# A change to a kernel

A Trainium2 kernel in raw Bass. Each change is traced through the code before it is run; then its result is given, and at the end why.

## The inputs

From the reference program:

~~~python
D_MODEL = 1024
BATCH = 1
SEQ = 1024
DEPTH = 2
DEC_BATCH = 1
DEC_SEQ = 32
PAST_LEN = 2048
CHUNK = 64
HEAD_DIM = 64
A_HEADS = 6
A_KV_HEADS = 2
A_GROUP = A_HEADS // A_KV_HEADS
WINDOW = 128
A_PAST_CHUNKS = WINDOW // CHUNK
B_HEADS = 5
B_PAST_CHUNKS = 8
B_REACH = B_PAST_CHUNKS * CHUNK
B_MAX_REL = 256
B_REL_SIZE = B_MAX_REL + CHUNK
C_HEADS = 5
C_QBLOCK = 128
FORGET_BIAS = 3.0
T5_BUCKETS = 32
T5_MAX_DIST = 128
D_FF = 4 * D_MODEL
ALPHA = (2 * DEPTH) ** 0.25
BETA = (8 * DEPTH) ** -0.25
LN_EPS = 1e-5
RMS_EPS = 1e-6
A_Q_W = A_HEADS * HEAD_DIM
A_KV_W = A_KV_HEADS * HEAD_DIM
B_W = B_HEADS * HEAD_DIM
C_W = C_HEADS * HEAD_DIM
IN_SIZES = (A_Q_W, A_KV_W, A_KV_W, B_W, B_W, B_W, C_W, C_W, C_W, C_HEADS)
IN_W = sum(IN_SIZES)
IN_SPLITS = tuple(sum(IN_SIZES[: i + 1]) for i in range(len(IN_SIZES) - 1))
kernel_name = "hybrid_streaming_encoder_step"
_drawn_inputs = setup_inputs
def setup_inputs(seed: int = 0) -> dict:
    key = jax.random.key(seed)
    ks = jax.random.split(key, 32)
    f32 = jnp.float32
    def nrm(k, shape, s=1.0):
        return s * jax.random.normal(k, shape, f32)
    la = min(WINDOW, PAST_LEN)
    lb = min(B_REACH, PAST_LEN)
    return {
        "x_prompt": nrm(ks[0], (BATCH, SEQ, D_MODEL)),
        "x_sample": nrm(ks[1], (DEC_BATCH, DEC_SEQ, D_MODEL)),
        "cache_a_k": nrm(ks[2], (DEPTH, DEC_BATCH, la, A_KV_HEADS, HEAD_DIM)),
        "cache_a_v": nrm(ks[3], (DEPTH, DEC_BATCH, la, A_KV_HEADS, HEAD_DIM)),
        "cache_b_k": nrm(ks[4], (DEPTH, DEC_BATCH, lb, B_HEADS, HEAD_DIM)),
        "cache_b_v": nrm(ks[5], (DEPTH, DEC_BATCH, lb, B_HEADS, HEAD_DIM)),
        "cache_c_k": nrm(ks[6], (DEPTH, DEC_BATCH, PAST_LEN, C_HEADS, HEAD_DIM)),
        "cache_c_v": nrm(ks[7], (DEPTH, DEC_BATCH, PAST_LEN, C_HEADS, HEAD_DIM)),
        "cache_c_lf": jax.nn.log_sigmoid(nrm(ks[8], (DEPTH, DEC_BATCH, PAST_LEN, C_HEADS)) + FORGET_BIAS),
        "c_prompt": nrm(ks[9], (BATCH, D_MODEL)),
        "c_sample": nrm(ks[10], (DEC_BATCH, D_MODEL)),
        "w_ada": nrm(ks[11], (DEPTH, D_MODEL, 6 * D_MODEL), D_MODEL ** -0.5),
        "b_ada": nrm(ks[12], (DEPTH, 6 * D_MODEL), 0.02),
        "w_in": nrm(ks[13], (DEPTH, D_MODEL, IN_W), D_MODEL ** -0.5),
        "a_sink": nrm(ks[14], (DEPTH, A_HEADS), 0.5),
        "t5_table": nrm(ks[15], (T5_BUCKETS, A_HEADS), 0.5),
        "b_rel": nrm(ks[16], (DEPTH, B_HEADS, B_REL_SIZE), 0.5),
        "b_f": FORGET_BIAS + nrm(ks[17], (DEPTH, C_HEADS), 0.5),
        "g_out": 1.0 + nrm(ks[18], (DEPTH, D_MODEL), 0.05),
        "w_out": nrm(ks[19], (DEPTH, D_MODEL, D_MODEL), BETA * D_MODEL ** -0.5),
        "ln1_g": 1.0 + nrm(ks[20], (DEPTH, D_MODEL), 0.05),
        "ln1_b": nrm(ks[21], (DEPTH, D_MODEL), 0.02),
        "w1": nrm(ks[22], (DEPTH, D_MODEL, D_FF), D_MODEL ** -0.5),
        "w2": nrm(ks[23], (DEPTH, D_FF, D_MODEL), BETA * D_FF ** -0.5),
        "ln2_g": 1.0 + nrm(ks[24], (DEPTH, D_MODEL), 0.05),
        "ln2_b": nrm(ks[25], (DEPTH, D_MODEL), 0.02),
    }
def setup_inputs(seed=0):
    import zlib
    import numpy as np
    out = dict(_drawn_inputs(seed))
    spreads = {}
    factors = {'cache_c_lf': 4.447, 'a_sink': 8.0, 'g_out': 3.925}
    for name, (base, spread) in spreads.items():
        noise = np.random.default_rng([zlib.crc32(name.encode()), seed]).standard_normal(out[name].shape)
        drawn = base * np.exp(spread * noise) if base else spread * noise
        out[name] = jnp.asarray(drawn.astype(out[name].dtype))
    for name, factor in factors.items():
        out[name] = (out[name] * factor).astype(out[name].dtype)
    return out
~~~

## The kernel

This version passes the check below. Parts that the changes do not touch are left out, as marked.

~~~python
import math
from contextlib import ExitStack
import numpy as np
import concourse.bass as bass
from concourse import mybir
F32 = mybir.dt.float32
F32R = mybir.dt.float32r
ALU = mybir.AluOpType
ACT = mybir.ActivationFunctionType
AX_X = mybir.AxisListType.X
P = 128
D = 1024
KT = D // P
DEPTH = 2
SEQ, DEC = 1024, 32
PAST = 2048
T = SEQ + DEC
NPT = SEQ // P
NTT = NPT + 1
NB = 352
HD = 64
AH, AKV, BH, CH = 6, 2, 5, 5
WIN, REACH = 128, 512
ALPHA = float((2 * DEPTH) ** 0.25)
LN_EPS, RMS_EPS = 1e-5, 1e-6
QSCALE = HD ** -0.5
MASKED = -1.0e30
IN_CH, OUT_CH = 10, 4
# ... lines 29 to 36 left out
CW = 2048
# ... lines 38 to 41 left out
VW = KT * VC
FROWS, CROWS = NTT * 5, PAST // P * 5
EXT_A, EXT_B = 2 * P + 127, 5 * P + 127
def rows_of(t):
    return P if t < NPT else DEC
def build(nc, io):
# ... lines 48 to 54 left out
    scr_x1 = nc.dram_tensor("x_between_norms", [T, D], F32, kind="Internal").ap()
    scr_a = nc.dram_tensor("scr_bias_a", [AH, P * EXT_A], F32, kind="Internal").ap()
    scr_b = nc.dram_tensor("scr_bias_b", [DEPTH * BH, P * EXT_B], F32, kind="Internal").ap()
# ... lines 58 to 65 left out
    def at(name, off, shape, dt=F32):
        assert sbase + off + size(shape) <= limit, (name, sbase + off + size(shape), limit)
        return nc.alloc_sbuf_tensor_at(name, shape, dt, offset=sbase + off)
    with ExitStack() as ctx:
        def sem(name):
            return ctx.enter_context(nc.semaphore(name))
# ... lines 72 to 76 left out
        ident = keep("ident", [P, P])
        causal = keep("causal", [P, P])
        one = keep("one", [CROWS, 1])
        eps = keep("ln_eps", [P, 1])
# ... lines 81 to 84 left out
        mods = keep("mods", [P, 48, 2])
# ... lines 86 to 93 left out
        mvb = keep("tile_mean_var", [P, NTT, 2])
        rsb = keep("tile_rsqrt", [P, 5, 3 * NTT])
        mx = keep("row_max", [P, 4, 6])
        fig = at("row_figures", pos[0], [P, 7, NTT])
# ... lines 98 to 101 left out
        W0 = pos[0]
        WB = 4 * VW
        raw = [at(f"w_raw{s}", W0 + s * WB, [P, VW]) for s in range(2)]
        w_hi = [at(f"w_hi{s}", W0 + (2 + s) * WB, [P, VW], F32R) for s in range(2)]
        w_lo = [at(f"w_lo{s}", W0 + (4 + s) * WB, [P, VW], F32R) for s in range(2)]
        U0 = W0 + 6 * WB
        Q0 = U0 + 67584
# ... lines 109 to 119 left out
        row_junk = at("row_products", W0 + WB, [P, D])
        gate_s = at("gate_sample", W0 + WB + 4096, [DEC, D])
        gate_p = at("gate_prompt", Q0 + 86016, [P, D])
        wo_hi = w_hi + [at(f"w_out_hi{s}", Q0 + 8192 + 16384 * s, [P, CW], F32R) for s in range(2)]
        wo_lo = w_lo + [at(f"w_out_lo{s}", Q0 + 16384 + 16384 * s, [P, CW], F32R) for s in range(2)]
# ... lines 125 to 130 stand in the diff
        KS0 = V0 + (size([P, NTT, VF]) + 31) // 32 * 32
        k_st = at("k_stage", KS0, [P, KVW])
# ... lines 133 to 140 left out
        ln_g = at("ln_gain", Q0 + 77824, [P, D])
        ln_b = at("ln_bias", Q0 + 81920, [P, D])
# ... lines 143 to 182 left out
        psum = ctx.enter_context(nc.psum_tensor("psum", [P, 8, 512], F32))
        lin = [psum[:, 0:3, 0:NB], psum[:, 3:6, 0:NB]]
        wide = [psum[:, 2 * i:2 * i + 2, :].rearrange("p a b -> p (a b)") for i in range(4)]
        tr2 = [w.rearrange("p (b c) -> p b c", c=P) for w in wide]
        all_sems = []
        def S(name):
            s = sem(name)
            all_sems.append(s)
            return s
# ... lines 192 to 194 left out
        class Own:
            def __init__(self, eng, own):
                self.eng, self.own, self.count, self.last = eng, own, counts, None
            def did(self, ins, s=None):
                s = self.own if s is None else s
                ins.then_inc(s, 1)
                self.count[id(s)] = self.count.get(id(s), 0) + 1
                self.last = (s, self.count[id(s)])
            def settle(self):
                self.eng.wait_ge(*self.last)
# ... lines 205 to 208 left out
        row_x = [sem(f"x_rows_loaded{t}") for t in range(NTT)]
# ... lines 210 to 226 left out
        def sp_conditions(sp, stage, l, first=0, last=None):
# ... lines 228 to 249 left out
        raw_in = [S("weights_loaded0"), S("weights_loaded1")]
        raw_free, w_ready, w_used, pool_step = S("raw_free"), S("weights_split"), S("split_free"), S("pool_steps")
# ... lines 252 to 296 left out
        def pool_weights(pool, first, count):
            if first < IN_CH:
                for n in range(first, first + count):
                    pool_split(pool, n, n % 2)
            else:
                pairs(pool, first, count, lambda n, s: pool_split(pool, n, s))
# ... lines 303 to 311 left out
        def tile_stats(own, x, t, done=None):
            r, s = rows_of(t), t % 2
            for h in range(2):
                own.did(own.eng.bn_stats(stats[0:r, s, h, :], x[:, 512 * h:512 * h + 512]))
            own.settle()
            own.did(own.eng.bn_aggr(mvb[0:r, t, :], stats[0:r, s, :, :].rearrange("p a b -> p (a b)")), done)
# ... lines 318 to 342 left out
        def turned_feed(pe, use, depth, turn_tiles=None):
# ... lines 344 to 359 left out
        def turned_project(pe, use, n, s, done):
            def depth(k):
                if k == 0:
                    pe.wait_ge(w_ready, n + 1)
                for m in range(2):
                    c = 256 * k + P * m
                    for b in range(3):
                        for w, a in ((w_hi, u_hi), (w_lo, u_hi), (w_hi, u_lo)):
                            mm = pe.matmul(lin[m][:, b, :], w[s][:, c:c + P], a[:, k, b * NB:(b + 1) * NB],
                                           start=(k == 0 and w is w_hi and a is u_hi), stop=(k == KT - 1 and a is u_lo))
                    if k == KT - 1:
                        mm.then_inc(done, 1)
            turned_feed(pe, use, depth)
        def read_turned_rows(act, use, scale, shift, between=None):
            base = (KT + 1) * use
            for k in range(KT):
                act.wait_ge(t_turned, base + k + 2)
                if k >= 1:
                    act.wait_ge(t_lo, base + k)
                if shift is None:
                    act.activation(turned[k % 2][:], wide[3], ACT.Copy, scale=scale[:, k:k + 1]).then_inc(t_read, 1)
                else:
                    act.activation(turned[k % 2][:], wide[3], ACT.Identity, bias=mods[:, shift + k, 0:1],
                                   scale=mods[:, scale + k, 0:1]).then_inc(t_read, 1)
                if between is not None:
                    between(k)
# ... lines 386 to 414 left out
        t_turned, t_read, t_lo = S("rows_turned"), S("turned_rows_read"), S("turned_rows_low")
        r_var, r_log, r_root, dve_step = S("rows_var"), S("rows_log"), S("rows_root"), S("dve_steps")
# ... lines 417 to 443 left out
        f_mm, f_ev = S("f_out_done"), S("f_out_read")
        f_rms_act = S("f_normed_act")
        f_figures, f_rms_bc, f_sq = S("f_figures"), S("f_normed_bc"), S("f_squares")
        f_rms = S("f_normed")
        f_ln, f_gp, f_gate = S("f_ln_loaded"), S("f_gate_rows"), S("f_gate_read")
# ... lines 449 to 455 stand in the diff
        heads = []
# ... lines 457 to 462 left out
        def row_count(t, l, n):
            return 16 * (3 * l + 2 + n if t < NPT else 2 * l + 1 + n)
        GROUPS = ((0, 384), (384, 320), (704, 320))
        span = {"a": 2, "b": 5, "c": NPT}
        def load_bias(sp, l, hn):
            g, h = heads[hn][0:2]
            if g == "a":
                dst, src = bias_h[hn % 2][:, 0:2 * P], bass.AP(scr_a.tensor, h * P * EXT_A + 127,
                                                               [[EXT_A - 1, P], [1, 2 * P]])
            elif g == "b":
                dst, src = bias_h[hn % 2][:, 0:5 * P], bass.AP(scr_b.tensor, (l * BH + h) * (P * EXT_B) + 127,
                                                               [[EXT_B - 1, P], [1, 5 * P]])
            else:
                if h == 0:
                    sp.wait_ge(b_fout, 32)
                dst, src = bias_h[hn % 2][:].rearrange("p (i t) -> p i t", t=P), \
                    bass.AP(scr_f.tensor, h * P, [[0, P], [CH * P, NPT], [1, P]])
            sp.dma_start(dst, src).then_inc(d_bias[hn % 2], 16)
# ... lines 481 to 496 left out
        def sp_chunks(sp, l, first=0, last=None):
# ... lines 498 to 533 left out
        def begin_dve(dve, l):
            own = Own(dve, dve_step)
            figures_begin(own)
            for t in range(NTT):
                dve.wait_ge(row_x[t], 16)
# ... lines 539 to 549 left out
            dve.wait_ge(ada_mm, sum(ADA_PE[:l + 1]))
# ... lines 551 to 558 left out
        def chain_stores(sp, u, dst, first, last):
            for t in range(first, last):
                if t < NPT:
# ... lines 562 to 573 stand in the diff
                x = x_all[:, t, :]
                pool.wait_ge(f_yn, NPT * u + t + 1)
                own.did(pool.tensor_tensor(x, x, ln_g[:], ALU.mult))
                own.settle()
                own.did(pool.tensor_tensor(x, x, ln_b[:], ALU.add), f_x1)
        def chain_act(act, u, junk_rows, final):
            own = Own(act, act_step)
            def roots(n):
                t = min(n, NPT)
                r = rows_of(t)
                act.wait_ge(f_var, (NTT + (not final)) * u + n + 1)
                own.did(act.activation(fig[0:r, 1, t:t + 1], fig[0:r, 0, t:t + 1], ACT.Ln))
                own.settle()
                own.did(act.activation(fig[0:r, 2, t:t + 1], fig[0:r, 1, t:t + 1], ACT.Exp, scale=-0.5), f_root)
# ... lines 588 to 591 left out
            def norm(t, done):
                x = x_all[:, t, :]
                own.did(act.activation(x, x, ACT.Identity, bias=fig[:, 3, t:t + 1], scale=fig[:, 4, t:t + 1]), done)
            def second_sums(t):
                x = x_all[:, t, :]
                act.wait_ge(f_x1, NPT * u + t + 1)
                own.settle()
                own.did(act.activation(junk_rows[:], x, ACT.Copy, accum_out=fig[:, 5, t:t + 1]))
                own.settle()
                own.did(act.activation(fig[:, 6, t:t + 1], fig[:, 5, t:t + 1], ACT.Copy, scale=-1.0 / D))
                own.settle()
                own.did(act.activation(junk_rows[:], x, ACT.Square, bias=fig[:, 6, t:t + 1], accum_out=fig[:, 0, t:t + 1]))
                own.settle()
# ... lines 605 to 619 left out
        def chain_dve(own, u, rows, loaded, gate, after_sums, final):
            dve = own.eng
            def sum_rows(t):
                r = rows_of(t)
                out, x = wide[t % 3][0:r, :], x_all[0:r, t, :]
                if gate is not None and t == NPT:
                    dve.wait_ge(f_gate, 2)
                dve.wait_ge(f_mm, NTT * u + t + 1)
                dve.wait_ge(row_x[t], row_count(t, *loaded))
                if gate is not None:
                    own.did(dve.tensor_tensor(out, out, gate(t), ALU.mult))
                    own.settle()
                own.did(dve.scalar_tensor_tensor(x, rows[0:r, t, :], ALPHA, out, ALU.mult, ALU.add), f_ev)
                own.settle()
                first_figures(t)
            def first_figures(t):
                r = rows_of(t)
                tile_stats(own, x_all[0:r, t, :], t)
                own.settle()
                own.did(dve.tensor_scalar(fig[0:r, 0, t:t + 1], mvb[0:r, t, 1:2], LN_EPS, None, ALU.add), f_var)
            def refine(t, minus_mean, done):
                r = rows_of(t)
                v, r0, shift, scale = (fig[0:r, i, t:t + 1] for i in (0, 2, 3, 4))
# ... lines 643 to 648 left out
                if minus_mean is None:
                    ins = dve.scalar_tensor_tensor(shift, mvb[0:r, t, 0:1], -1.0, scale, ALU.mult, ALU.mult)
                else:
                    ins = dve.tensor_tensor(shift, minus_mean, scale, ALU.mult)
                own.did(ins, done)
            def second(t):
                dve.wait_ge(f_sum, NPT * u + t + 1)
                own.did(dve.tensor_scalar(fig[:, 0, t:t + 1], fig[:, 0, t:t + 1], 1.0 / D, LN_EPS, ALU.mult, ALU.add))
                own.settle()
                refine(t, fig[:, 6, t:t + 1], f_fig2)
            def normed(t, done=None):
                r = rows_of(t)
                x = x_all[0:r, t, :]
                own.settle()
                own.did(dve.tensor_scalar(x, x, fig[0:r, 4, t:t + 1], fig[0:r, 3, t:t + 1], ALU.mult, ALU.add), done)
            roots = (NTT + (not final)) * u
            for k in range(NTT):
# ... lines 666 to 670 left out
                dve.wait_ge(f_root, roots + k + 1)
# ... lines 672 to 674 left out
            dve.wait_ge(f_ln, 32 * (u + 1))
# ... lines 676 to 678 left out
            own.did(dve.tensor_tensor(x, x, ln_b[0:DEC, :], ALU.add), f_last)
            if final:
                return
            second(NPT - 2)
            own.settle()
# ... lines 684 to 690 stand in the diff
            for t in range(NTT):
                r = rows_of(t)
                if t >= 3:
                    pe.wait_ge(f_ev, t - 2)
                for k in range(KT):
                    mm = pe.transpose(wide[t % 3][0:r, k * P:(k + 1) * P], acc[:, k, t * P:t * P + r], ident[:])
                mm.then_inc(f_mm, 1)
                between(t)
        def mlp_rows_loaded(sp, first, last):
            for t in range(first, last):
                sp.dma_start(mlp_x[0:rows_of(t), t, :], scr_x1[t * P:t * P + rows_of(t), :]).then_inc(row_x[t], 16)
        def second_norm(sp, l):
            sp.dma_start(ln_g[:], io["ln2_g"][bass.ds(l, 1), :].broadcast_to([P, D])).then_inc(f_ln, 16)
            sp.dma_start(ln_b[:], io["ln2_b"][bass.ds(l, 1), :].broadcast_to([P, D])).then_inc(f_ln, 16)
        with nc.Block() as block:
            @block.sync
            def _(sp):
# ... lines 708 to 717 left out
                for t in range(NTT):
                    sp.dma_start(x_all[0:rows_of(t), t, :], x_rows(0, t)).then_inc(row_x[t], 16)
# ... lines 720 to 784 left out
        for l in range(DEPTH):
# ... lines 786 to 1187 left out
                    def normed(hn):
                        o, s = o_h[hn % 2], hn % 2
                        pool.wait_ge(d_den, hn + 1)
                        pool.wait_ge(d_out, NPT * (hn + 1))
                        inv = rden[:, NPT * s:NPT * (s + 1)].rearrange("p (a b) -> p a b", b=1).broadcast_to([P, NPT, HD])
                        own.settle()
                        own.did(pool.tensor_tensor(o[:], o[:], inv, ALU.mult), d_norm)
                        own.settle()
# ... lines 1196 to 1434 left out
            with nc.Block() as block:
# ... lines 1436 to 1611 left out
                def _(dve):
# ... lines 1613 to 1617 left out
                    def logits(n):
# ... lines 1619 to 1623 left out
                        bias = bias_s[n % 2]
# ... lines 1625 to 1631 left out
                        for i, (c0, w) in enumerate(cs):
# ... lines 1633 to 1635 left out
                            low = mx[0:r, n % 4, i:i + 1] if len(cs) > 1 else nmx[0:r, n % 4:n % 4 + 1]
# ... lines 1637 to 1664 left out
                    for k in range(NI + 2):
# ... lines 1666 to 1668 left out
                            head_out(k - 2)
                        if k >= 3:
# ... lines 1671 to 1678 stand in the diff
            with nc.Block() as block:
                @block.sync
                def _(sp):
                    sp_weights(sp, l, IN_CH + 2, OUT_CH - 2)
# ... lines 1683 to 1696 stand in the diff
                    pool.wait_ge(f_figures, 1)
                    pool.tensor_tensor(scaled_ident[1][:], ident_rows, figure_columns(1, P), ALU.mult).then_inc(f_rms, 1)
                    for g, c0 in ((1, 640), (2, 704)):
                        x = x_all[:, 0:NPT, c0:c0 + HD]
                        pool.tensor_tensor(x, x, figure_columns(g, HD), ALU.mult).then_inc(f_rms, 1)
                    pool.tensor_tensor(scaled_ident[2][:], ident_rows, figure_columns(2, P), ALU.mult).then_inc(f_rms, 1)
# ... lines 1703 to 1712 stand in the diff
                        for k in range(KT):
# ... lines 1714 to 1724 stand in the diff
                    gate_rows(0, P, wide[0])
                    pe.wait_ge(f_rms_act, len(GROUPS))
# ... lines 1727 to 1738 left out
                    def first_three(k):
                        if k == 0:
# ... lines 1741 to 1759 stand in the diff
                    squares(act, NPT)
                    tile_roots(act, 3 * NTT, 2 - USE, r_var, r_log, r_root)
                    act.wait_ge(f_figures, 1)
                    for g, (c0, w) in enumerate(GROUPS):
                        x = x_all[0:DEC, NPT, c0:c0 + w]
                        act.activation(x, o_smp[:, c0:c0 + w], ACT.Copy, scale=rsb[0:DEC, 4, 3 * NPT + g:3 * NPT + g + 1]).then_inc(f_rms_act, 1)
                    act.wait_ge(f_gp, 1)
                    act.activation(gate_p[:], wide[0], ACT.Copy).then_inc(f_gate, 1)
                    read_turned_rows(act, 1, g_out, None)
# ... lines 1769 to 1775 stand in the diff
                    own.did(dve.memset(fig[:, 6, :], 0.0))
                    squares_bc(own, NPT)
# ... lines 1778 to 1783 left out
                    own.did(dve.tensor_scalar(squares[:, :, 1:3], squares[:, :, 1:3], 1.0 / GROUPS[1][1], RMS_EPS,
                                              ALU.mult, ALU.add), r_var)
                    refine_tiles(own, 3 * NTT, 2 - USE, r_root, f_figures)
                    own.settle()
# ... lines 1788 to 1795 stand in the diff
                def step(i, par):
                    up(i, (UP0 + 1) % 2, 2 * i + (UP0 - 1), 10 * i - 8, par, False)
                    down(i - 1, UP0 % 2, 2 * i + UP0, 10 * i - 6, 1 - par, False)
                step(1, 1)
                with eng.Fori(0, (MLP_BLK - 2) // 2) as j:
                    for r in range(2):
                        step(2 * j + (r + 2), r)
                down(MLP_BLK - 1, LASTN % 2, LASTN, 10 * MLP_BLK - 8, (MLP_BLK - 1) % 2, True)
            with nc.Block() as block:
# ... lines 1805 to 1810 stand in the diff
                    mlp_rows_loaded(sp, 0, NTT)
                    if l + 1 < DEPTH:
                        sp_chunks(sp, l + 1, 0, 3)
                @block.gpsimd
                def _(pool):
                    def low(i, m, par):
                        pool.wait_ge(h_hid, 2 * i + (m + 1))
                        pool.tensor_tensor(h_lo[par][:, m, :], h_r[m][:], h_hi[par][:, m, :].bitcast(F32),
                                           ALU.subtract).then_inc(h_rdy, 1)
                    def up(i, s, n, g, par, first):
                        if not first:
                            pool_split(pool, n + 1, 1 - s)
                        low(i, 0, par)
                        if first:
                            low(i, 1, par)
                    def down(i, s, n, g, par, last):
# ... lines 1827 to 1840 stand in the diff
                            pe.wait_ge(h_ev[m], 5 * i - 3)
                            three_pass(pe, lin[m], s, [256 * k + P * m for k in range(KT)], u_hi, u_lo).then_inc(h_mm, 1)
                    def down(i, s, n, g, par, last):
                        pe.wait_ge(w_ready, n + 1)
                        pe.wait_ge(h_rdy, 2 * i + 2)
                        for m in range(KT):
                            pe.wait_ge(h_ev[m % 2], 5 * i + (2 + m // 2 + (not last)))
                            three_pass(pe, lin[m % 2], s, [D * k + P * m for k in range(2)], h_hi[par], h_lo[par])\
                                .then_inc(h_mm, 1)
                    mlp(pe, up, down)
                @block.scalar
                def _(act):
# ... lines 1853 to 1859 stand in the diff
                                act.wait_ge(h_rdy, 2 * i + (m - 1))
                            act.wait_ge(h_mm, g + (m + 1))
                            if m == 1:
                                act.sem_inc(w_used, 1)
                            act.activation(h_r[m][:].rearrange("p (b c) -> p b c", c=NB), lin[m], ACT.Relu).then_inc(h_ev[m], 1)
                            act.wait_ge(h_sqd, 2 * i + (m + 1))
                            act.activation(h_hi[par][:, m, :], h_r[m][:], ACT.Copy).then_inc(h_hid, 1)
                    mlp(act, up, lambda *a: None)
                @block.vector
                def _(dve):
# ... lines 1870 to 1875 left out
                    def down(i, s, n, g, par, last):
                        for m in range(KT):
                            dve.wait_ge(h_mm, g + (m + 1))
                            if m == KT - 1:
                                dve.sem_inc(w_used, 1)
                            for b0, b1, c0, c1, c in ((0, 2, 0, NB, 0), (2, 3, 0, SEQ - 2 * NB, 0), (2, 3, SEQ - 2 * NB, NB, 1)):
                                a = acc[:, m, b0 * NB + c0:(b1 - 1) * NB + c1].rearrange("p (b c) -> p b c", b=b1 - b0)
                                y = lin[m % 2][:, b0:b1, c0:c1]
                                if isinstance(i, int) and i == 0:
                                    ins = dve.tensor_scalar(a, y, mods[:, 40 + m, c:c + 1], None, ALU.mult)
# ... lines 1886 to 1893 stand in the diff
            numbers = sorted(s.num for s in all_sems)
            assert numbers == list(range(numbers[0], numbers[-1] + 1))
            nc.gpsimd.sem_clear(range(numbers[0], numbers[-1] + 1))
            nc.all_engine_barrier()
        with nc.Block() as block:
# ... lines 1899 to 1904 left out
            def _(pool):
                own = Own(pool, pool_row)
                pool.wait_ge(f_ln, 32)
# ... lines 1908 to 1928 left out
def t5_onehot():
    rel = np.arange(EXT_A) - 255
    half, exact = 16, 8
# ... lines 1932 to 1943 left out
def kernel(x_prompt, x_sample, cache_a_k, cache_a_v, cache_b_k, cache_b_v, cache_c_k, cache_c_v, cache_c_lf,
# ... lines 1945 to 1983 left out
    io, ins = {}, {}
    for name, a in arrays.items():
        a = np.ascontiguousarray(a)
        ins[f"in_{name}"] = a
        io[name] = nc.dram_tensor(f"in_{name}", a.shape, mybir.dt.from_np(a.dtype), kind="ExternalInput").ap()
    for name, shape in _OUT_SHAPES.items():
        io[name] = nc.dram_tensor(f"out_{name}", shape, F32, kind="ExternalOutput").ap()
# ... lines 1991 to 1997 left out
~~~

## The check

Each version is built for the chip and then run in the instruction-level simulator with its race detector on. The run must end, and the outputs must be finite and agree with the reference within bounds. A version can fail by a data race, a semaphore race, a deadlock, NaN or inf, wrong values, a read of memory that it has not written, or a refusal by the build. The simulator fills memory that was never written with NaN and refuses most reads of bytes that still belong to an earlier tile.

## Change 1, to the kernel above

~~~diff
--- before.py
+++ after.py
@@ -125,6 +125,9 @@
         x_all = at("row_tiles", Q0 + 40960, [P, NTT, D])
         u_hi = at("u_hi", U0, [P, KT, T], F32R)
         u_lo = at("u_lo", U0 + 33792, [P, KT, T], F32R)
+        u_raw = at("u_rows_turned", U0 + 33792, [P, KT, T])
+        up_hi = at("w_up_hi", Q0, [P, CW], F32R)
+        up_lo = at("w_up_lo", W0, [P, CW], F32R)
         qk = at("qk_t", Q0, [P, Q_TILES + K_TILES, T])
         V0 = Q0 + (Q_TILES + K_TILES) * T * 4
         v_tok = at("v_rows", V0, [P, NTT, VF])
@@ -449,7 +452,8 @@
         f_var, f_root, f_fig, f_yn, f_x1, f_sum, f_xn = (S("f_variances"), S("f_roots"), S("f_row_figures"), S("f_sum_normed"),
                                                          S("f_x1"), S("f_second_sums"), S("f_x1_normed"))
         f_fig2, f_last = S("f_second_figures"), S("f_sample_x1")
-        f_st = [S(f"rows_stored{i}") for i in range(4)]
+        u_half, f_xs = S("u_half_read_vector"), S("f_sample_normed")
+        f_st = [S(f"rows_stored{i}") for i in range(4)] + [S("sample_rows_stored")]
         act_step, pool_row = S("act_steps"), S("pool_rows")
         h_mm, h_ev = S("h_tile_done"), [S("h_tile_read0"), S("h_tile_read1")]
         h_sqd, h_hid, h_rdy = S("h_squared"), S("h_high"), S("h_ready")
@@ -562,12 +566,12 @@
                     sp.wait_ge(f_x1, NPT * u + t + 1)
                 else:
                     sp.wait_ge(f_last, u + 1)
-                sp.dma_start(dst(t), x_all[0:rows_of(t), t, :]).then_inc(f_st[t % 4], 16)
+                sp.dma_start(dst(t), x_all[0:rows_of(t), t, :]).then_inc(f_st[t % 4 if t < NPT else 4], 16)
         def stored(t, u):
-            return 16 * ((3 if t % 4 == 0 else 2) * u + t // 4 + 1)
+            return 16 * (2 * u + t // 4 + 1) if t < NPT else 16 * (u + 1)
         def chain_stored(sp, uses):
-            for i in range(4):
-                sp.wait_ge(f_st[i], 16 * uses * (3 if i == 0 else 2))
+            for i in range(5):
+                sp.wait_ge(f_st[i], 16 * uses * (2 if i < 4 else 1))
         def chain_pool(own, u, first, last):
             pool = own.eng
             for t in range(first, last):
@@ -684,7 +688,7 @@
             first_figures(t)
             dve.wait_ge(f_root, roots + NTT + 1)
             refine(t, None, None)
-            dve.wait_ge(f_st[0], stored(NPT, u))
+            dve.wait_ge(f_st[4], stored(NPT, u))
             normed(t, f_xn)
             second(NPT - 1)
         def rows_back(pe, between):
@@ -1671,8 +1675,195 @@
                             squares_bc(own, k - 3)
             UP0 = IN_CH + OUT_CH
             USE = min(l, 1)
-            def bank_pair(t):
-                return wide[t % 3]
+            FED = 2 * (KT + 1)
+            ROWS = (0, 1, NPT) + tuple(range(2, NPT))
+            def bank_pair(p):
+                return wide[p % 3]
+            def turned_halves(p):
+                return (2, 5) if p == NPT - 1 else (6, 7)
+            def first_up(pe, b):
+                for m in range(2):
+                    for k in range(KT):
+                        c = 256 * k + P * m
+                        for w, a in ((up_hi, u_hi), (up_lo, u_hi), (up_hi, u_lo)):
+                            mm = pe.matmul(lin[m][:, b, :], w[:, c:c + P], a[:, k, b * NB:(b + 1) * NB],
+                                           start=(k == 0 and w is up_hi and a is u_hi), stop=(k == KT - 1 and a is u_lo))
+                    if b == 2:
+                        mm.then_inc(h_mm, 1)
+            VARS = (0, 1, 2, 3, NTT, 4, 5, 6, 7, 8)
+            def out_act(act, u, junk_rows):
+                own = Own(act, act_step)
+                def roots(p):
+                    t = ROWS[p] if p < NTT else NPT
+                    r = rows_of(t)
+                    act.wait_ge(f_var, (NTT + 1) * u + VARS.index(p) + 1)
+                    own.did(act.activation(fig[0:r, 1, t:t + 1], fig[0:r, 0, t:t + 1], ACT.Ln))
+                    own.settle()
+                    own.did(act.activation(fig[0:r, 2, t:t + 1], fig[0:r, 1, t:t + 1], ACT.Exp, scale=-0.5), f_root)
+                def norm(t, done):
+                    x = x_all[:, t, :]
+                    own.did(act.activation(x, x, ACT.Identity, bias=fig[:, 3, t:t + 1], scale=fig[:, 4, t:t + 1]), done)
+                def second_sums(t):
+                    x = x_all[:, t, :]
+                    act.wait_ge(f_x1, NPT * u + t + 1)
+                    own.settle()
+                    own.did(act.activation(junk_rows[:], x, ACT.Copy, accum_out=fig[:, 5, t:t + 1]))
+                    own.settle()
+                    own.did(act.activation(fig[:, 6, t:t + 1], fig[:, 5, t:t + 1], ACT.Copy, scale=-1.0 / D))
+                    own.settle()
+                    own.did(act.activation(junk_rows[:], x, ACT.Square, bias=fig[:, 6, t:t + 1], accum_out=fig[:, 0, t:t + 1]))
+                    own.settle()
+                    own.did(act.activation(fig[:, 1, t:t + 1], fig[:, 0, t:t + 1], ACT.Ln, scale=1.0 / D, bias=eps[:]))
+                    own.settle()
+                    own.did(act.activation(fig[:, 2, t:t + 1], fig[:, 1, t:t + 1], ACT.Exp, scale=-0.5), f_sum)
+                def first_norm(t):
+                    act.wait_ge(f_fig, NTT * u + ROWS.index(t) + 1)
+                    norm(t, f_yn)
+                def second_norm_of(t):
+                    act.wait_ge(f_fig2, NPT * u + t + 1)
+                    act.wait_ge(f_st[t % 4], stored(t, u))
+                    norm(t, f_xn)
+                def read_half(t):
+                    p = ROWS.index(t)
+                    act.wait_ge(t_turned, FED + p + 1)
+                    for dst in (u_raw, u_hi):
+                        for k in range(KT // 2):
+                            ins = act.activation(dst[:, k, t * P:(t + 1) * P],
+                                                 psum[:, turned_halves(p)[0], k * P:(k + 1) * P], ACT.Identity,
+                                                 bias=mods[:, 24 + k, 0:1], scale=mods[:, 32 + k, 0:1])
+                    ins.then_inc(t_read, 1)
+                for t in range(2):
+                    roots(t)
+                    first_norm(t)
+                roots(2)
+                second_sums(0)
+                second_norm_of(0)
+                roots(3)
+                first_norm(2)
+                second_sums(1)
+                second_norm_of(1)
+                roots(NTT)
+                for t in range(3, NPT):
+                    second_sums(t - 1)
+                    roots(t + 1)
+                    first_norm(t)
+                    second_norm_of(t - 1)
+                    for q in {4: (0, 1), 5: (2,), 6: (3, 4), 7: (5,)}.get(t, ()):
+                        read_half(q)
+                second_sums(NPT - 1)
+                second_norm_of(NPT - 1)
+                read_half(NPT - 2)
+                read_half(NPT - 1)
+            def out_dve(own, u):
+                dve = own.eng
+                def first_figures(t):
+                    r = rows_of(t)
+                    tile_stats(own, x_all[0:r, t, :], t)
+                    own.settle()
+                    own.did(dve.tensor_scalar(fig[0:r, 0, t:t + 1], mvb[0:r, t, 1:2], LN_EPS, None, ALU.add), f_var)
+                def sum_rows(p):
+                    t = ROWS[p]
+                    r = rows_of(t)
+                    out, x = bank_pair(p)[0:r, :], x_all[0:r, t, :]
+                    if t == NPT:
+                        dve.wait_ge(f_gate, 2)
+                    dve.wait_ge(f_mm, NTT * u + p + 1)
+                    dve.wait_ge(row_x[t], row_count(t, l, 1))
+                    own.did(dve.tensor_tensor(out, out, gate_p[:] if t < NPT else gate_s[:], ALU.mult))
+                    own.settle()
+                    own.did(dve.scalar_tensor_tensor(x, x, ALPHA, out, ALU.mult, ALU.add), f_ev)
+                    own.settle()
+                    first_figures(t)
+                def refine(t, minus_mean, done):
+                    r = rows_of(t)
+                    v, r0, shift, scale = (fig[0:r, i, t:t + 1] for i in (0, 2, 3, 4))
+                    own.did(dve.scalar_tensor_tensor(scale, r0, v, r0, ALU.mult, ALU.mult))
+                    own.settle()
+                    own.did(dve.tensor_scalar(scale, scale, -0.5, 1.5, ALU.mult, ALU.add))
+                    own.settle()
+                    own.did(dve.tensor_tensor(scale, scale, r0, ALU.mult))
+                    own.settle()
+                    if minus_mean is None:
+                        ins = dve.scalar_tensor_tensor(shift, mvb[0:r, t, 0:1], -1.0, scale, ALU.mult, ALU.mult)
+                    else:
+                        ins = dve.tensor_tensor(shift, minus_mean, scale, ALU.mult)
+                    own.did(ins, done)
+                def second(t):
+                    dve.wait_ge(f_sum, NPT * u + t + 1)
+                    own.did(dve.tensor_scalar(fig[:, 0, t:t + 1], fig[:, 0, t:t + 1], 1.0 / D, LN_EPS, ALU.mult, ALU.add))
+                    own.settle()
+                    refine(t, fig[:, 6, t:t + 1], f_fig2)
+                def normed(x, t, done):
+                    r = rows_of(t)
+                    own.settle()
+                    own.did(dve.tensor_scalar(x, x, fig[0:r, 4, t:t + 1], fig[0:r, 3, t:t + 1], ALU.mult, ALU.add), done)
+                def gained(t, done):
+                    x = x_all[0:rows_of(t), t, :]
+                    dve.wait_ge(f_ln, 32 * (u + 1))
+                    own.settle()
+                    own.did(dve.tensor_tensor(x, x, ln_g[0:rows_of(t), :], ALU.mult))
+                    own.settle()
+                    own.did(dve.tensor_tensor(x, x, ln_b[0:rows_of(t), :], ALU.add), done)
+                    own.settle()
+                def step(p):
+                    sum_rows(p)
+                    if p == NTT - 1:
+                        dve.sem_inc(w_used, OUT_CH)
+                    dve.wait_ge(f_root, (NTT + 1) * u + VARS.index(p) + 1)
+                    refine(ROWS[p], None, f_fig)
+                def gains(first, count, c, r):
+                    return mods[:, first:first + count, c:c + 1].broadcast_to([P, count, r])
+                def read_half(t):
+                    p, c = ROWS.index(t), slice(t * P, (t + 1) * P)
+                    dve.wait_ge(t_turned, FED + p + 1)
+                    for dst in (u_raw, u_hi):
+                        for k in range(KT // 2, KT):
+                            ins = dve.tensor_scalar(dst[:, k, c], psum[:, turned_halves(p)[1], (k - 4) * P:(k - 3) * P],
+                                                    mods[:, 32 + k, 0:1], mods[:, 24 + k, 0:1], ALU.mult, ALU.add)
+                    own.did(ins, u_half)
+                def read_sample():
+                    c = slice(SEQ, T)
+                    dve.wait_ge(t_turned, FED + 3)
+                    own.did(dve.tensor_tensor(u_raw[:, :, c], psum[:, 6, 0:KT * DEC].rearrange("p (k c) -> p k c", c=DEC),
+                                              gains(32, KT, 1, DEC), ALU.mult), u_half)
+                    own.settle()
+                    own.did(dve.tensor_tensor(u_raw[:, :, c], u_raw[:, :, c], gains(24, KT, 1, DEC), ALU.add))
+                    own.settle()
+                    own.did(dve.tensor_copy(u_hi[:, :, c], u_raw[:, :, c]))
+                    own.settle()
+                    own.did(dve.tensor_tensor(u_lo[:, :, c], u_raw[:, :, c], u_hi[:, :, c].bitcast(F32), ALU.subtract))
+                t, x = NPT, x_all[0:DEC, NPT, :]
+                step(0)
+                step(1)
+                step(2)
+                normed(x, t, None)
+                gained(t, f_last)
+                second(0)
+                step(3)
+                second(1)
+                own.settle()
+                first_figures(t)
+                dve.wait_ge(f_root, (NTT + 1) * u + VARS.index(NTT) + 1)
+                refine(t, None, None)
+                dve.wait_ge(f_st[4], stored(NPT, u))
+                normed(x, t, f_xs)
+                for q in range(4, NTT):
+                    step(q)
+                    second(q - 2)
+                    if q == 5:
+                        read_half(0)
+                        read_half(1)
+                    elif q == 6:
+                        read_sample()
+                        read_half(2)
+                    elif q >= 7:
+                        for t in {7: (3, 4), 8: (5,)}[q]:
+                            read_half(t)
+                dve.wait_ge(f_yn, NPT * u + NPT)
+                gained(NPT - 1, f_x1)
+                read_half(NPT - 2)
+                second(NPT - 1)
+                read_half(NPT - 1)
             ident_rows = ident[:].rearrange("p (t c) -> p t c", t=1).broadcast_to([P, NPT, P])
             def figure_columns(g, n):
                 return rsb[:, 4, 0:3 * NPT].rearrange("p (t g) -> p t g", g=3)[:, :, g:g + 1].broadcast_to([P, NPT, n])
@@ -1683,14 +1874,15 @@
                     sp.wait_ge(t_turned, 2 * (KT + 1))
                     if l > 0:
                         chain_stored(sp, 1)
-                    for t in range(NTT):
+                    for t in ROWS:
                         r = rows_of(t)
                         sp.dma_start(x_all[0:r, t, :], x_rows(l, t)).then_inc(row_x[t], 16)
-                        if t == 2:
+                        if t == NPT:
                             sp.dma_start(ln_g[:], io["ln1_g"][bass.ds(l, 1), :].broadcast_to([P, D])).then_inc(f_ln, 16)
                             sp.dma_start(ln_b[:], io["ln1_b"][bass.ds(l, 1), :].broadcast_to([P, D])).then_inc(f_ln, 16)
                     sp_weights(sp, l, UP0, 1)
-                    chain_stores(sp, USE, lambda t: scr_x1[t * P:t * P + rows_of(t), :], 0, NTT)
+                    for t in ROWS:
+                        chain_stores(sp, USE, lambda t: scr_x1[t * P:t * P + rows_of(t), :], t, t + 1)
                 @block.gpsimd
                 def _(pool):
                     own = Own(pool, pool_row)
@@ -1703,10 +1895,30 @@
                     pool.wait_ge(t_lo, (KT + 1) + 2)
                     for j in (2, 3):
                         pool_split(pool, IN_CH + j, (IN_CH + j) % 2, wo_hi[j], wo_lo[j])
+                    pool.wait_ge(t_lo, 2 * (KT + 1))
+                    pool.wait_ge(raw_in[0], UP0 * 8 + 16)
+                    pool.tensor_copy(up_hi[:], raw[0][:, 0:CW]).then_inc(pool_step, 1)
+                    pool.wait_ge(pool_step, 2 * UP0 + 1)
+                    pool.tensor_tensor(up_lo[:], raw[0][:, 0:CW], up_hi[:].bitcast(F32), ALU.subtract).then_inc(pool_step, 1)
+                    pool.wait_ge(pool_step, 2 * UP0 + 2)
+                    pool.sem_inc(w_ready, 1)
+                    pool.sem_inc(raw_free, 1)
+                    def low(t):
+                        x = (slice(None), slice(None), slice(t * P, (t + 1) * P))
+                        pool.wait_ge(t_read, FED + t + 1)
+                        pool.wait_ge(u_half, ROWS.index(t) + 1)
+                        pool.tensor_tensor(u_lo[x], u_raw[x], u_hi[x].bitcast(F32), ALU.subtract).then_inc(t_lo, 1)
                     pool.wait_ge(f_ln, 32 * (USE + 1))
-                    chain_pool(own, USE, 0, NPT)
-                    pool.wait_ge(f_last, USE + 1)
-                    pool_weights(pool, UP0, 1)
+                    chain_pool(own, USE, 0, 4)
+                    low(0)
+                    chain_pool(own, USE, 4, 5)
+                    low(1)
+                    chain_pool(own, USE, 5, 6)
+                    low(2)
+                    low(3)
+                    chain_pool(own, USE, 6, 7)
+                    for t in range(4, NPT):
+                        low(t)
                 @block.tensor
                 def _(pe):
                     def gate_rows(c, r, out):
@@ -1714,11 +1926,11 @@
                             mm = pe.matmul(out[0:r, k * P:(k + 1) * P], mods[:, 16 + k, c:c + 1].broadcast_to([P, r]), ident[:],
                                            start=True, stop=True)
                         mm.then_inc(f_gp, 1)
-                    def depth(t, k, half):
-                        r = rows_of(t)
+                    def depth(p, k, half):
+                        t, r = ROWS[p], rows_of(ROWS[p])
                         c = D * (k % 2) + 512 * half
                         for w, u in ((wo_hi, u_hi), (wo_lo, u_hi), (wo_hi, u_lo)):
-                            mm = pe.matmul(bank_pair(t)[0:r, 512 * half:512 * half + 512], u[:, k, t * P:t * P + r],
+                            mm = pe.matmul(bank_pair(p)[0:r, 512 * half:512 * half + 512], u[:, k, t * P:t * P + r],
                                            w[k // 2][:, c:c + 512], start=(k == 0 and w is wo_hi and u is u_hi),
                                            stop=(k == KT - 1 and u is u_lo))
                         return mm
@@ -1741,19 +1953,52 @@
                             pe.wait_ge(f_gate, 1)
                         if k % 2 == 0:
                             pe.wait_ge(w_ready, IN_CH + k // 2 + 1)
-                        for t in range(3):
+                        for p in range(3):
                             for half in range(2):
-                                mm = depth(t, k, half)
+                                mm = depth(p, k, half)
                             if k == KT - 1:
                                 mm.then_inc(f_mm, 1)
                     turned_feed(pe, 1, first_three, turn_scaled)
                     gate_rows(1, DEC, wide[3])
-                    for t in range(3, NTT):
-                        pe.wait_ge(f_ev, NTT * USE + t - 2)
+                    def turn_tile(p):
+                        t = ROWS[p]
+                        r = rows_of(t)
+                        if p == NPT - 1:
+                            pe.wait_ge(f_ev, NTT * USE + NTT)
+                        elif p >= 1:
+                            seen = p if p < NPT else NPT - 1
+                            pe.wait_ge(t_read, FED + sum(q < NPT for q in ROWS[:seen]))
+                            pe.wait_ge(u_half, seen)
+                        if t < NPT:
+                            pe.wait_ge(f_xn, NTT * USE + t + 1)
+                        else:
+                            pe.wait_ge(f_xs, 1)
+                        for k in range(KT):
+                            if t < NPT:
+                                out = psum[:, turned_halves(p)[k // 4], k % 4 * P:(k % 4 + 1) * P]
+                            else:
+                                out = psum[:, 6, k * DEC:(k + 1) * DEC]
+                            mm = pe.transpose(out, x_all[0:r, t, k * P:(k + 1) * P], ident[0:r, 0:r])
+                        mm.then_inc(t_turned, 1)
+                    pe.wait_ge(f_gate, 2)
+                    for p in range(3, NTT):
+                        pe.wait_ge(f_ev, NTT * USE + p - 2)
                         for half in range(2):
                             for k in range(KT):
-                                mm = depth(t, k, half)
+                                mm = depth(p, k, half)
+                            if half == 0 and p >= 6:
+                                turn_tile(2 * p - 11)
                         mm.then_inc(f_mm, 1)
+                        if p >= 5:
+                            turn_tile(2 * p - 10)
+                    pe.wait_ge(w_ready, UP0 + 1)
+                    pe.wait_ge(f_ev, NTT * USE + NTT - 1)
+                    pe.wait_ge(t_lo, FED + 3)
+                    first_up(pe, 0)
+                    turn_tile(NPT - 1)
+                    pe.wait_ge(t_lo, FED + 6)
+                    first_up(pe, 1)
+                    turn_tile(NPT)
                 @block.scalar
                 def _(act):
                     load_tables(act)
@@ -1769,7 +2014,7 @@
                     act.wait_ge(f_gp, 2)
                     act.wait_ge(raw_free, UP0 + 2)
                     act.activation(gate_s[:], wide[3][0:DEC, :], ACT.Copy).then_inc(f_gate, 1)
-                    chain_act(act, USE, row_junk, False)
+                    out_act(act, USE, row_junk)
                 @block.vector
                 def _(dve):
                     own = Own(dve, dve_step)
@@ -1788,8 +2033,7 @@
                     own.did(dve.tensor_tensor(scaled_ident[0][:], ident_rows, figure_columns(0, P), ALU.mult), f_rms_bc)
                     own.settle()
                     split_turned_rows(own, 1, g_out, None)
-                    chain_dve(own, USE, x_all, (l, 1), lambda t: gate_p[:] if t < NPT else gate_s[:],
-                              lambda: dve.sem_inc(w_used, OUT_CH), False)
+                    out_dve(own, USE)
             LASTN = UP0 + 2 * MLP_BLK - 1
             def mlp(eng, up, down):
                 up(0, UP0 % 2, UP0, 0, 0, True)
@@ -1805,6 +2049,7 @@
                 @block.sync
                 def _(sp):
                     sp_weights(sp, l, UP0 + 1, 1)
+                    sp.wait_ge(h_mm, 2)
                     sp_weights(sp, l, UP0 + 2, 2 * MLP_BLK - 2)
                     chain_stored(sp, USE + 1)
                     sp.wait_ge(h_mm, 10 * MLP_BLK - 8)
@@ -1827,14 +2072,13 @@
                         if not last:
                             pool_split(pool, n + 1, 1 - s)
                             low(i + 1, 1, 1 - par)
-                    pool.wait_ge(t_lo, 2 * (KT + 1) + 6)
                     pool_weights(pool, UP0 + 1, 1)
                     mlp(pool, up, down)
                 @block.tensor
                 def _(pe):
                     def up(i, s, n, g, par, first):
                         if first:
-                            turned_project(pe, 2, n, s, h_mm)
+                            first_up(pe, 2)
                             return
                         pe.wait_ge(w_ready, n + 1)
                         for m in range(2):
@@ -1853,7 +2097,6 @@
                     load_tables(act)
                     act.sem_inc(h_ev[0], 1)
                     act.sem_inc(h_ev[1], 1)
-                    read_turned_rows(act, 2, 32, 24)
                     def up(i, s, n, g, par, first):
                         for m in range(2):
                             if not first:
@@ -1886,8 +2129,6 @@
                                 else:
                                     ins = dve.scalar_tensor_tensor(a, y, mods[:, 40 + m, c:c + 1], a, ALU.mult, ALU.add)
                             ins.then_inc(h_ev[m % 2], 1)
-                    split_turned_rows(Own(dve, dve_step), 2, 32, 24)
-                    dve.wait_ge(t_lo, 3 * (KT + 1))
                     mlp(dve, up, down)
             nc.all_engine_barrier()
             counts.clear()
~~~

### Trace

1. Hunks in order.
- Layout: `u_raw` (same bytes as `u_lo`), `up_hi` at Q0 (8192 bytes), `up_lo` at W0 (on `raw[0]`).
- Semaphores: `u_half`, `f_xs`, a fifth `f_st`; `stored` and `chain_stored` recounted.
- Out block helpers: `ROWS`, `turned_halves`, `first_up`, `out_act`, `out_dve`.
- SP: loads and stores in `ROWS` order.
- Pool: chunk UP0 split early, `low(t)`, tile 7 left to the vector engine.
- PE: `depth` by p, `turn_tile`, `first_up` for b=0 and 1.
- Act and vector calls replaced.
- MLP: `sp.wait_ge(h_mm, 2)`, `first_up(pe, 2)`, third turned feed and its waits removed.

2. Store counts. Prompt tiles t%4 give two stores per slot per use, so `16 * (2*u + t//4 + 1)`: tile 7, u=1 gives 64 on f_st[3]. The sample has its own slot, 16*(u+1). `chain_stored` asks 32 and 16 per use. These agree. Semaphores are cleared at each layer's end, so `u_half` and `f_xs` start at 0.

3. Order of variances. ROWS = (0,1,8,2,3,4,5,6,7). The vector engine raises `f_var` for p=0,1,2,3, the sample's second figures, then p=4..8. `VARS` names that order, and act calls roots 0,1,2,3,NTT,4..8. For p=4 both sides use 10u+6. Ten per use matches the old `(NTT + (not final)) * u`. The earlier use's `f_fig` increments are partly in left-out lines; NTT per use is not contradicted.

4. Does `f_x1` have a semaphore race, with pool raising it for tiles 0..6 and vector for tile 7? Vector reaches `gained(NPT - 1, f_x1)` after `second(6)`, which waits `f_sum` at 8u+7. Act raises that after `second_sums(6)`, which waited `f_x1` at 8u+7. So all seven pool increments precede the vector one.

5. Deadlock in the first trips. Act: roots(0), first_norm(0), roots(1), first_norm(1), roots(2), second_sums(0). Vector: step(0), step(1), step(2), sample gained, `second(0)`. Pool tile 0 needs f_yn 1 and the ln loads. SP stores 0, 1, sample (needs f_last), then 2. second_norm_of(0) needs `f_fig2` 1, raised before step(3). roots(3) then serves step(3). Nothing waits backwards.

6. Middle trip. PE issues turn(0) after p=5; act t=4 reads tiles 0 and 1 after `f_fig2` 4, which vector gives at q=5 before its own halves. turn(1), after p=6 half 0, waits t_read FED+1 and u_half 1, both reads of tile 0. Pool `low(0)` needs those same values and precedes chain tile 4, which act needs only at t=5. turn(2) is the sample: t_read FED+2, u_half 2, `f_xs` 1. turn(3) waits u_half 3, raised on the instruction that reads the sample from bank 6. At q=7, step(7) gets f_mm 8 before turn(4), and chain tile 6 follows low(3), whose t_read FED+4 comes at act t=6.

7. Last trips. step(8) gets f_mm 9 and roots(8). Vector does second(6), read_half(5) after turn(6), then waits f_yn 8, which act raises before second_norm_of(6). It raises f_x1 8, so act's second_sums(7) proceeds. PE waits w_ready 15 and t_lo FED+3, runs b=0, turn(7); then t_lo FED+6 needs low(5): t_read FED+6, u_half 7, all before. turn(8) needs f_xn of tile 7, which needs second(7), after vector's read_half(6), supplied by turn(7). No cycle.

8. Is FED right for `t_read`? `read_turned_rows` shows eight increments a use, starting at `t_turned` base+2. The ninth would belong to the sample; its reader is in left-out lines. For `t_lo`, nine a use is printed (the removed `3 * (KT + 1)`). A ninth t_read is consistent, and no printed line denies it.

9. PSUM banks. Sums use banks 0..5 by p%3. b=0 writes banks 0 and 3, last read by p=6 and p=7; `f_ev` at +8 covers both. turn(7) writes banks 2 and 5 after f_ev +9. b=1 writes 1 and 4, also after +9. turn(8) reuses 6 and 7 after u_half 7 and t_read FED+6, the reads of p=6. b=2 writes 2 and 5 in the next block, after the reads of tile 6. The Trainium skill calls two engines in one bank and quadrant a collision even for reads: act reads only 6 (or 2) and vector 7 (or 5), and the sample in 6 follows t_read FED+2. turn calls between halves touch other banks than the sums.

10. Are u bytes overwritten while PE still reads them? read_half(t) writes only columns of tile t, after turn_tile(p), which PE issues after depth(p). The Trainium skill states that matmuls complete in program order, so t_turned covers them. `low` reads u_raw and writes u_lo element over element, after both halves. b=0 reads columns 0..351, tiles 0..2: t_lo FED+3. b=1 reads 352..703, tiles 2..5: FED+6. b=2 needs tiles 5..7 and the sample, finished before the block ends.

11. Weights of UP0. raw_in[0] at 14*8+16 = 128 is the eighth load of slot 0. pool_step 29 and 30 fit two per chunk. `up_lo` overwrites raw[0] in place by one subtraction. raw_free is raised while up_lo is still live, so would chunk 16 overwrite it? `sp.wait_ge(h_mm, 2)` stands before that load, and both increments come with b=2. Chunk 15 goes to raw[1], after the junk rows are dead.

12. `up_hi` ends at Q0+8192, exactly where `wo_hi[2]` begins. An earlier tenant there would be in left-out lines; `pool.wait_ge(t_lo, 2 * (KT + 1))` follows the whole turned feed. In the MLP, act writes h_r[0] at h_mm 1 while PE still reads up_hi for m=1; h_r's address is left out.

13. The sample now runs in `first_three`. Its u columns per k must be ready; the same feed served turned_project, whose b=2 includes columns 1024..1055. gate_s is covered by f_gate 2, gate_p by the chain through f_mm.

14. Same-engine hazards. Each vector instruction has at most one PSUM input; pool touches SBUF only.

15. Removed waits: the MLP's t_lo waits guarded the old feed, now finished before the block boundary. Forecast: no fault follows from printed lines. The riskiest new access is chunk 16's load over up_lo, closed by `sp.wait_ge(h_mm, 2)`; the residual doubt lies in unseen addresses at Q0 and unseen counts.

Verdict before the run: it passes the check (chance of passing: 75 in 100).

### Result

The version passed the check.

## Why change 1 passed

A near version failed with a semaphore race:

~~~text
SemaphoreRace: SP (I-8569) increments semaphore 238:rows_stored0 from 16 to 32 and is not ordered after Activation (I-9488)'s wait for it >= 16, which can be met by SP (I-8565) (incremented it to 16) and also by this update: on hardware the wait may pass after either.
~~~

From that version to this one:

~~~diff
--- before.py
+++ after.py
@@ -454,5 +454,5 @@
         f_fig2, f_last = S("f_second_figures"), S("f_sample_x1")
         u_half, f_xs = S("u_half_read_vector"), S("f_sample_normed")
-        f_st = [S(f"rows_stored{i}") for i in range(4)]
+        f_st = [S(f"rows_stored{i}") for i in range(4)] + [S("sample_rows_stored")]
         act_step, pool_row = S("act_steps"), S("pool_rows")
         h_mm, h_ev = S("h_tile_done"), [S("h_tile_read0"), S("h_tile_read1")]
@@ -567,10 +567,10 @@
                 else:
                     sp.wait_ge(f_last, u + 1)
-                sp.dma_start(dst(t), x_all[0:rows_of(t), t, :]).then_inc(f_st[t % 4], 16)
+                sp.dma_start(dst(t), x_all[0:rows_of(t), t, :]).then_inc(f_st[t % 4 if t < NPT else 4], 16)
         def stored(t, u):
-            return 16 * ((3 if t % 4 == 0 else 2) * u + t // 4 + 1)
+            return 16 * (2 * u + t // 4 + 1) if t < NPT else 16 * (u + 1)
         def chain_stored(sp, uses):
-            for i in range(4):
-                sp.wait_ge(f_st[i], 16 * uses * (3 if i == 0 else 2))
+            for i in range(5):
+                sp.wait_ge(f_st[i], 16 * uses * (2 if i < 4 else 1))
         def chain_pool(own, u, first, last):
             pool = own.eng
@@ -689,5 +689,5 @@
             dve.wait_ge(f_root, roots + NTT + 1)
             refine(t, None, None)
-            dve.wait_ge(f_st[0], stored(NPT, u))
+            dve.wait_ge(f_st[4], stored(NPT, u))
             normed(t, f_xn)
             second(NPT - 1)
@@ -1680,7 +1680,4 @@
             def bank_pair(p):
                 return wide[p % 3]
-            def first_store(t, u):
-                done = 2 if t == NPT else t // 4 + (2 if t == 4 else 1)
-                return 16 * ((3 if t % 4 == 0 else 2) * u + done)
             def turned_halves(p):
                 return (2, 5) if p == NPT - 1 else (6, 7)
@@ -1725,5 +1722,5 @@
                 def second_norm_of(t):
                     act.wait_ge(f_fig2, NPT * u + t + 1)
-                    act.wait_ge(f_st[t % 4], first_store(t, u))
+                    act.wait_ge(f_st[t % 4], stored(t, u))
                     norm(t, f_xn)
                 def read_half(t):
@@ -1849,5 +1846,5 @@
                 dve.wait_ge(f_root, (NTT + 1) * u + VARS.index(NTT) + 1)
                 refine(t, None, None)
-                dve.wait_ge(f_st[0], first_store(NPT, u))
+                dve.wait_ge(f_st[4], stored(NPT, u))
                 normed(x, t, f_xs)
                 for q in range(4, NTT):
~~~

The near version broke at the store semaphore. `ROWS` now sends the sample third, and `second_norm_of(0)` on Activation waits for tile 0's store before rewriting that tile.

In the near version tile 0, the sample and tile 4 all raised `f_st[t % 4]`, that is slot 0. The message names SP raising `rows_stored0` from 16 to 32 without order after Activation's wait for 16. In the reordered first use SP's stores on slot 0 run tile 0, the sample, tile 4, so the rise from 16 to 32 is the sample's store. SP issues it after `f_last`, which needs nothing later from Activation than `roots(2)`, and Activation runs that before `second_norm_of(0)`. Nothing printed orders it after the completion of tile 0's store either. So the wait for 16 could be met by either update. The Trainium skill's DMA page states the matching hazard: with two DMAs in flight on one semaphore, one's early engine completions can fill the other's count.

The passing line is `f_st[t % 4 if t < NPT else 4]`. Slot 0 then holds tiles 0 and 4 only. Tile 4's store waits `f_x1` 8u+5, so pool's tile 4, so `f_yn` 8u+5. Activation raises that in `first_norm(4)`, after `second_norm_of(0)`. The same chain serves tiles 1 to 3, with 5 to 7 following, except that tile 7's `f_x1` comes from the vector engine, after its wait for `f_yn` 8u+8. The old `chain_stores` sent the sample after tile 7, and with that order the shared slot passed the check.

The trace in hindsight. The forecast was right. Step 12 is false in one point: it places any earlier tenant at Q0 in left-out lines, but the diff's context prints one, `qk = at("qk_t", Q0, [P, Q_TILES + K_TILES, T])`; its uses are left out. Step 2 recounted `stored` and `chain_stored` (64 for tile 7 at u=1, 32 and 16 per use) correctly, but it stopped at totals and never asked whether a later store could meet an earlier wait on the same slot. Steps 5 and 6 hold the parts of that order without applying them to `f_st`: `f_last` comes early, and act's second norms precede the later tiles. Step 15 named the load over `up_lo` as riskiest instead. Step 8 (nine `t_read` a use) and step 12 (the last use of `qk` at Q0, the address of `h_r`) rested on left-out lines. The pass settles those doubts for the simulator only; a run on the chip is not run.

To carry over. When a change reorders stores that share a counting semaphore, check for each wait that the next increment of that semaphore is ordered after the wait or after the increments that the wait counted, beyond recounting the totals.
